# A change to a kernel

A Trainium2 kernel in raw Bass for eight cores. Each change is traced through the code before it is run; then its result is given, and at the end why.

## The inputs

From the reference program:

~~~python
D_MODEL = 1024
BATCH = 8
SEQ = 8192
DEPTH = 2
ATTN_WIDTH = D_MODEL // 2
HGRN_WIDTH = D_MODEL - ATTN_WIDTH
HEAD_DIM = 64
N_ATTN_HEADS = ATTN_WIDTH // HEAD_DIM
HGRN_EXPAND = 128
N_HGRN_HEADS = HGRN_WIDTH // HGRN_EXPAND
HGRN_HEAD_DIM = HGRN_WIDTH // N_HGRN_HEADS
DILATED_CONFIGS = ((128, 1), (512, 4), (2048, 16))
ATTN_BLOCK = 128
ROPE_THETA = 500000.0
ROPE_DIM = HEAD_DIM // 4
HGRN_CHUNK = 64
D_FF = 2816
FFN_RES_WEIGHT = 0.5
DEEPNORM_ALPHA = (2 * DEPTH) ** 0.25
DEEPNORM_BETA = (8 * DEPTH) ** -0.25
LN_EPS = 1e-5
RMS_EPS = 1e-6
N_SUBLAYERS = 3
IN_SPLITS = [int(s) for s in np.cumsum([ATTN_WIDTH] * 3 + [HGRN_WIDTH] * 3)]
IN_COLS = 3 * ATTN_WIDTH + 4 * HGRN_WIDTH
kernel_name = 'hybrid_dilated_attn_hgrn2_macaron'
def setup_inputs(seed: int = 0) -> dict:
    key = jax.random.key(seed)
    ks = jax.random.split(key, 16)
    nrm = jax.random.normal
    x = nrm(ks[0], (BATCH, SEQ, D_MODEL), jnp.float32)
    c = nrm(ks[1], (BATCH, D_MODEL), jnp.float32)
    positions = jnp.broadcast_to(jnp.arange(SEQ, dtype=jnp.int32)[None, :], (BATCH, SEQ))
    ln_g = 1.0 + 0.02 * nrm(ks[2], (DEPTH, N_SUBLAYERS, D_MODEL), jnp.float32)
    ln_b = 0.02 * nrm(ks[3], (DEPTH, N_SUBLAYERS, D_MODEL), jnp.float32)
    ada_w = nrm(ks[4], (DEPTH, D_MODEL, N_SUBLAYERS * 3 * D_MODEL), jnp.float32) * (0.1 * D_MODEL ** -0.5)
    ada_b = 0.02 * nrm(ks[5], (DEPTH, N_SUBLAYERS * 3 * D_MODEL), jnp.float32)
    ffn1_w_in = nrm(ks[6], (DEPTH, D_MODEL, 2 * D_FF), jnp.float32) * D_MODEL ** -0.5
    ffn1_w_out = nrm(ks[7], (DEPTH, D_FF, D_MODEL), jnp.float32) * (D_FF ** -0.5 * DEEPNORM_BETA)
    ffn2_w_in = nrm(ks[8], (DEPTH, D_MODEL, 2 * D_FF), jnp.float32) * D_MODEL ** -0.5
    ffn2_w_out = nrm(ks[9], (DEPTH, D_FF, D_MODEL), jnp.float32) * (D_FF ** -0.5 * DEEPNORM_BETA)
    mix_w_in = nrm(ks[10], (DEPTH, D_MODEL, IN_COLS), jnp.float32) * D_MODEL ** -0.5
    mix_w_out = nrm(ks[11], (DEPTH, D_MODEL, D_MODEL), jnp.float32) * (D_MODEL ** -0.5 * DEEPNORM_BETA)
    hgrn_norm_w = 1.0 + 0.02 * nrm(ks[12], (DEPTH, HGRN_WIDTH), jnp.float32)
    hgrn_lb_logits = 0.5 * nrm(ks[13], (DEPTH, HGRN_WIDTH), jnp.float32)
    return {'x': x, 'c': c, 'positions': positions, 'ln_g': ln_g, 'ln_b': ln_b,
            'ada_w': ada_w, 'ada_b': ada_b,
            'ffn1_w_in': ffn1_w_in, 'ffn1_w_out': ffn1_w_out,
            'ffn2_w_in': ffn2_w_in, 'ffn2_w_out': ffn2_w_out,
            'mix_w_in': mix_w_in, 'mix_w_out': mix_w_out,
            'hgrn_norm_w': hgrn_norm_w, 'hgrn_lb_logits': hgrn_lb_logits}
~~~

## The kernel

This version passes the check below. Parts that the changes do not touch are left out, as marked.

~~~python
import math
from contextlib import ExitStack
import numpy as np
import concourse.bass as bass
import concourse.mybir as mybir
from concourse.bass_utils import run_bass_kernel_spmd
F32 = mybir.dt.float32
BF16 = mybir.dt.bfloat16
I32 = mybir.dt.int32
AF = mybir.ActivationFunctionType
ALU = mybir.AluOpType
D = 1024
NCH = 8
# ... lines 14 to 18 left out
LN_EPS = 1e-5
# ... lines 20 to 33 left out
class Tracker:
    def __init__(self, nc, es):
        self.nc = nc
        self.es = es
# ... lines 38 to 41 left out
        for n in self.engs:
            self.sems[n] = es.enter_context(nc.semaphore("s_" + n))
# ... lines 44 to 70 left out
    def op(self, en, deps, inst_fn):
        if en == "pool" and self.pool_serial:
            self.wait(en, self.last(en))
        self.wait(en, deps)
        inst = inst_fn(self.engs[en])
        self.cnt[en] += 1
        inst.then_inc(self.sems[en], 1)
        return ("e_" + en, self.sems[en], self.cnt[en])
    def last(self, en):
# ... lines 80 to 82 left out
    def dma(self, en, deps, dname, out, in_):
        self.wait(en, deps)
        d = self.dsem(dname, en == "pool")
        self.engs[en].dma_start(out=out, in_=in_).then_inc(d[0], 16)
        d[1] += 16
        return self.dtok(dname)
# ... lines 89 to 92 left out
    def barrier(self):
        toks = self.all_tokens()
        for en in self.engs:
            self.wait(en, toks)
        self.alias = {}
class Buf:
    def __init__(self, t):
        self.t = t
        self.w = {}
        self.r = {}
# ... lines 103 to 120 left out
def opb(tr, en, reads, writes, fn, deps=None):
    tok = tr.op(en, _deps(reads, writes, deps, en), fn)
    _mark(tok, reads, writes)
    return tok
def dmab(tr, en, dname, reads, writes, out, in_, deps=None):
    tok = tr.dma(en, _deps(reads, writes, deps), dname, out, in_)
    _mark(tok, reads, writes)
    return tok
# ... lines 129 to 147 left out
class Builder:
    def __init__(self, S, layers=DEPTH, debug_outs=(), stop_after=None):
        self.S = S
        self.layers = layers
        self.debug_outs = debug_outs
        self.stop_after = stop_after
    def sb(self, es, name, shape, dt):
        self.uid = getattr(self, "uid", 0) + 1
        return es.enter_context(self.nc.sbuf_tensor("sb%d_%s" % (self.uid, name), shape, dt))
    def ps(self, es, name, shape, dt=F32):
        self.uid = getattr(self, "uid", 0) + 1
        return es.enter_context(self.nc.psum_tensor("ps%d_%s" % (self.uid, name), shape, dt))
    def build(self):
        S = self.S
# ... lines 162 to 164 left out
        self.x_in = dt_("x", [S, D], F32, kind="ExternalInput").ap()
# ... lines 166 to 179 left out
        self.xT = [scratch("xT0", [D, S], F32), scratch("xT1", [D, S], F32)]
# ... lines 181 to 183 left out
        self.lnr = scratch("lnr", [2, S], F32)
        self.cosT = scratch("cosT", [128, S], F32)
        self.sinT = scratch("sinT", [128, S], F32)
        with ExitStack() as es:
# ... lines 188 to 190 left out
            self.tr.barrier()
        return nc
    def setup(self, es):
        nc, tr = self.nc, self.tr
        self.ident_f = self.sb(es, "ident_f", [128, 128], F32)
        self.ident_b = self.sb(es, "ident_b", [128, 128], BF16)
        self.ones_b = self.sb(es, "ones_b", [128, 128], BF16)
# ... lines 198 to 211 left out
        es0 = ExitStack()
        cst = self.sb(es0, "cst", [128, NCST], F32)
        t0 = tr.dma("sp", None, "setup_c", cst[:], self.consts_in)
        tok = tr.op("dve", t0, lambda e: e.tensor_copy(out=self.ident_f[:], in_=cst[:, 0:128]))
# ... lines 216 to 220 left out
        tok1 = tr.op("pool", None, lambda e: e.memset(self.ones_b[:], 1.0))
        tok2 = tr.op("pool", None, lambda e: e.memset(self.epst[:, 0:1], LN_EPS / (ALPHA * ALPHA)))
# ... lines 223 to 225 left out
        self.const_tok = [tokc, tok1, tok3, tok4, t0]
        with ExitStack() as es2:
            vraw = self.sb(es2, "vraw", [128, 3, 128], F32)
            pst = self.ps(es2, "pst", [128, 512], F32)
            psa = self.ps(es2, "psa", [128, 512], F32)
# ... lines 231 to 234 left out
            for i in range(3):
                toks.append(tr.dma("sp", None, "setup_v%d" % i, vraw[0:nrow[i], i, :],
                                   self.vecs_in[i * 128:i * 128 + nrow[i], :]))
            tp = None
            for i in range(3):
                tp = tr.op("pe", [toks[i], tok], lambda e: e.transpose(
# ... lines 241 to 246 stand in the diff
                tl = tr.dma("sp", free[cb % 2], "adaw%d" % (cb % 2), buf[:],
                            self.ada_w[0, :, cb * 1024:(cb + 1) * 1024].rearrange("(c p) n -> p c n", p=128))
                tm = None
                for j in range(8):
                    col = cb * 8 + j
                    for kc in range(8):
                        tm = tr.op("pe", [tl, tc], lambda e: e.matmul(
                            psa[:, col:col + 1], lhsT=buf[:, kc, j * 128:(j + 1) * 128], rhs=cond[:, kc:kc + 1],
                            start=(kc == 0), stop=(kc == 7)))
                free[cb % 2] = tm
# ... lines 257 to 263 stand in the diff
                out=self.lbv[:, 4:8], in0=self.vecs[:, V_LB + 4:V_LB + 8], in1=self.vecs[:, V_LB:V_LB + 4], op=ALU.subtract))
            t3 = tr.op("act", t2, lambda e: e.activation(out=self.lbv[:, 4:8], in_=self.lbv[:, 4:8], func=AF.Sigmoid))
            t4 = tr.op("dve", t3, lambda e: e.tensor_scalar(
                out=self.oml[:], in0=self.lbv[:], scalar1=-1.0, scalar2=1.0, op0=ALU.mult, op1=ALU.add))
# ... lines 268 to 273 left out
            tr.barrier()
        es0.close()
    def mod_cols(self, l, sub, g, dep):
        tr = self.tr
        base = l * 72 + sub * 24 + g * 8
# ... lines 279 to 283 left out
        rw = 1.0 if sub == 1 else 0.5
        return tr.op("dve", dep, lambda e: e.tensor_scalar(
            out=o, in0=i, scalar1=1.0, scalar2=rw / ALPHA, op0=ALU.add, op1=ALU.mult))
    def rest_cols(self, dep):
        tok = None
        for l in range(DEPTH):
            for sub in range(3):
                for g in range(3):
                    if l * 72 + sub * 24 + g * 8 >= 40:
                        tok = self.mod_cols(l, sub, g, dep)
        self.combine(tok)
    def combine(self, tlast):
        tr = self.tr
        for l in range(DEPTH):
# ... lines 298 to 301 left out
            ta = tr.op("dve", tlast, lambda e: e.tensor_tensor(
                out=self.cmb[:, d0:d0 + 8], in0=self.vecs[:, g0:g0 + 8], in1=self.msc[:, m0 + 8:m0 + 16], op=ALU.mult))
            tb = tr.op("dve", tlast, lambda e: e.tensor_tensor(
                out=self.cmb[:, d0 + 8:d0 + 16], in0=self.vecs[:, b0:b0 + 8], in1=self.msc[:, m0 + 8:m0 + 16], op=ALU.mult))
            tr.op("dve", [ta, tb], lambda e: e.tensor_tensor(
                out=self.cmb[:, d0 + 8:d0 + 16], in0=self.cmb[:, d0 + 8:d0 + 16], in1=self.msc[:, m0:m0 + 8], op=ALU.add))
    def dump(self, name, ap, shape, dt=F32):
        if not self.debug_outs:
            return
        d = self.nc.dram_tensor("dbg_" + name, list(shape), dt, kind="ExternalOutput").ap()
        self.tr.dma("sp", self.tr.all_tokens(), "dbg", d, ap)
# ... lines 313 to 319 stand in the diff
            cur = 1 - cur
            if self.stop_after == ("ffn", l, 0):
                break
            self.attn(l)
            if self.stop_after == ("attn", l):
                break
            self.mixer_out(l, self.xT[cur], self.xT[1 - cur])
# ... lines 327 to 369 stand in the diff
            xin = [self.sb(es, "to_x%d" % i, [128, NCH, 512], F32) for i in range(2)]
            xo = [self.sb(es, "to_o%d" % i, [128, 4, D], F32) for i in range(2)]
            pss = [self.ps(es, "to_p%d" % i, [128, 512], F32) for i in range(4)]
            ps_free = [None] * 4
            xin_free = [None] * 2
            xo_free = [None] * 2
            nb = 0
            for it in range(S // 512):
                b = it % 2
                tl = tr.dma("sp", xin_free[b], "to_l%d" % b, xin[b][:],
                            src[:, it * 512:(it + 1) * 512].rearrange("(c p) t -> p c t", p=128))
                evs = []
                for j in range(4):
                    for h in range(2):
                        pb = nb % 4
                        nb += 1
                        tp = None
                        for cc in range(4):
                            c = h * 4 + cc
                            tp = tr.op("pe", [tl, ps_free[pb], self.const_tok], lambda e: e.transpose(
                                pss[pb][:, cc * 128:(cc + 1) * 128], xin[b][:, c, j * 128:(j + 1) * 128], self.ident_f[:]))
                        if (j + h) % 2 == 0:
                            te = tr.op("act", [tp, xo_free[b]], lambda e: e.copy(
                                out=xo[b][:, j, h * 512:(h + 1) * 512], in_=pss[pb][:]))
                        else:
                            te = tr.op("dve", [tp, xo_free[b]], lambda e: e.tensor_copy(
                                out=xo[b][:, j, h * 512:(h + 1) * 512], in_=pss[pb][:]))
                        ps_free[pb] = te
                        evs.append(te)
                xin_free[b] = tp
                ts = tr.dma("pool", evs, "to_s%d" % b,
                            self.out[it * 512:(it + 1) * 512, :].rearrange("(j p) d -> p j d", p=128), xo[b][:])
                xo_free[b] = ts
            tr.barrier()
    def rope_setup(self):
        nc, tr, S = self.nc, self.tr, self.S
        CW = min(2048, S)
        PI = math.pi
        with ExitStack() as es:
            posi = Buf(self.sb(es, "r_pi", [128, CW], I32))
            ang = Buf(self.sb(es, "r_ang", [128, CW], F32))
            m1 = Buf(self.sb(es, "r_m1", [128, CW], F32))
            m2 = Buf(self.sb(es, "r_m2", [128, CW], F32))
            cK = Buf(None)
            cK.w = {t[0]: t for t in self.const_tok}
            invf = self.ccol[:, 0:1]
            halfpi = self.ccol[:, 1:2]
            for i in range(S // CW):
                a, b = i * CW, (i + 1) * CW
                dmab(tr, "act", "r_l", [], [posi], posi.t[:], self.pos_in[0:1, a:b].partition_broadcast(128))
                opb(tr, "dve", [posi], [ang], lambda e: e.tensor_copy(out=ang.t[:], in_=posi.t[:]))
                opb(tr, "dve", [cK], [ang], lambda e: e.tensor_scalar(
                    out=ang.t[:], in0=ang.t[:], scalar1=invf, scalar2=None, op0=ALU.mult))
                C1 = 6.28125
                C2 = 2 * PI - C1
                opb(tr, "dve", [ang], [m1], lambda e: e.tensor_scalar(
                    out=m1.t[:], in0=ang.t[:], scalar1=1.0 / (2 * PI), scalar2=None, op0=ALU.mult))
                opb(tr, "dve", [m1], [posi], lambda e: e.tensor_copy(out=posi.t[:], in_=m1.t[:]))
                opb(tr, "dve", [posi], [m1], lambda e: e.tensor_copy(out=m1.t[:], in_=posi.t[:]))
                opb(tr, "dve", [m1], [ang], lambda e: e.scalar_tensor_tensor(
                    out=ang.t[:], in0=m1.t[:], scalar=-C1, in1=ang.t[:], op0=ALU.mult, op1=ALU.add))
                opb(tr, "dve", [m1], [ang], lambda e: e.scalar_tensor_tensor(
                    out=ang.t[:], in0=m1.t[:], scalar=-C2, in1=ang.t[:], op0=ALU.mult, op1=ALU.add))
                opb(tr, "dve", [], [ang], lambda e: e.tensor_scalar(
                    out=ang.t[:], in0=ang.t[:], scalar1=-PI, scalar2=PI, op0=ALU.max, op1=ALU.min))
                opb(tr, "dve", [ang], [m2], lambda e: e.scalar_tensor_tensor(
                    out=m2.t[:], in0=ang.t[:], scalar=-1.0, in1=ang.t[:], op0=ALU.mult, op1=ALU.max))
                opb(tr, "act", [ang], [m1], lambda e: e.activation(out=m1.t[:], in_=ang.t[:], func=AF.Sin))
                opb(tr, "act", [cK], [m2], lambda e: e.activation(out=m2.t[:], in_=m2.t[:], func=AF.Sin, bias=halfpi, scale=-1.0))
                dmab(tr, "act", "r_s1", [m1], [], self.sinT[:, a:b], m1.t[:])
                dmab(tr, "act", "r_s2", [m2], [], self.cosT[:, a:b], m2.t[:])
    def attn(self, l):
        nc, tr, S = self.nc, self.tr, self.S
        NSEG = S // 2048
        NIT = NSEG * 4
        tr.pool_serial = True
        with ExitStack() as es:
            B = lambda name, shape, dt: Buf(self.sb(es, name, shape, dt))
            P = lambda name, shape, dt=F32: Buf(self.ps(es, name, shape, dt))
            cK = Buf(None)
# ... lines 450 to 453 left out
            ht = [B("a_ht%d" % i, [128, NCH, 512], BF16) for i in range(4)]
# ... lines 455 to 471 left out
            pss = [P("a_ps%d" % i, [128, 2, 512]) for i in range(2)]
# ... lines 473 to 494 left out
            def pre(n):
                s_, jl = divmod(n, 4)
# ... lines 497 to 515 left out
                for g in range(2):
# ... lines 517 to 523 left out
                    t1, sh, dest = t1b[g], shb[g], rot[g][s_ % 2]
# ... lines 525 to 539 left out
            def projQK(i_):
                s_, c = divmod(i_, 4)
# ... lines 542 to 565 left out
                for g in range(2):
                    rb = rot[g][s_ % 2]
                    for hh in range(2):
                        src = rb.t[c * 32 + hh * 16:c * 32 + hh * 16 + 16, :]
# ... lines 570 to 586 left out
            def vview(i_):
                s_, c = divmod(i_, 4)
                cc = slice(c * 256, (c + 1) * 256)
                return s_, cc
            def ld16(i_, k):
                s_, cc = vview(i_)
# ... lines 593 to 598 left out
            def ld4(i_, T):
                s_, cc = vview(i_)
# ... lines 601 to 608 left out
            def ld1(i_, T):
                s_, cc = vview(i_)
# ... lines 611 to 621 left out
            NU = len(units)
            def unit_fns(i_):
                s_, c = divmod(i_, 4)
# ... lines 625 to 627 left out
                def kblk(o, b):
                    src = kc_
                    if o == 2:
                        if b < 0:
                            src, b = kp_, b + 16
                        return src, src and src.t[:].rearrange("p (m r) -> p r m", r=16)[:, b, :]
                    if o == 1:
                        T, r = b
                        if T < 0:
                            src, T = kp_, 3
                        return src, src and src.t[:].rearrange("p (t m r) -> p t r m", t=4, r=4)[:, T, r, :]
                    if b < 0:
                        src, b = kp_, 15
# ... lines 641 to 651 left out
                def scores(o, blks):
                    ps = pss[nxt("ps", 2)]
                    has = []
                    for x, b in enumerate(blks):
                        for cp in range(2):
                            src, kap = kblk(o, b if cp == 0 else prev(o, b))
# ... lines 658 to 741 left out
            def phaseB():
# ... lines 743 to 748 left out
                for i_ in range(NIT):
                    s_, c = divmod(i_, 4)
# ... lines 751 to 817 left out
            for i_ in range(NIT):
                ga, na = (phaseA(i_ + 1), 16 + (12 if i_ + 5 < NIT else 0)) if i_ + 1 < NIT else (None, 0)
                done, nb = 0, 2 * NU
# ... lines 821 to 831 left out
            tr.barrier()
        tr.pool_serial = False
    def mixer_out(self, l, src, dst):
        nc, tr, S = self.nc, self.tr, self.S
        T = 512
        NT = S // T
# ... lines 838 to 843 left out
        with ExitStack() as es:
            B = lambda name, shape, dt: Buf(self.sb(es, name, shape, dt))
            P = lambda name, shape, dt=F32: Buf(self.ps(es, name, shape, dt))
            cK = Buf(None)
            cK.w = {t[0]: t for t in self.const_tok + self.lb_tok + self.setup_tok}
            wh = [B("h_w%d" % i, [128, NCH, 512], BF16) for i in range(4)]
            wo = [B("h_wo%d" % i, [128, 2, D], BF16) for i in range(4)]
            ht = [B("h_ht%d" % i, [128, NCH, T], BF16) for i in range(2)]
# ... lines 852 to 858 left out
            SG = [[B("h_SG%d%d" % (h, i), [128, T], BF16) for i in range(2)] for h in range(4)]
# ... lines 860 to 867 left out
            ob = [Buf(ob_t) for _ in range(4)]
# ... lines 869 to 872 left out
            xt = [[B("h_x%d%d" % (i, c), [128, T], F32) for c in range(NCH)] for i in range(2)]
            zb = [B("h_zb%d" % i, [128, T], BF16) for i in range(2)]
            zq = [B("h_zq%d" % i, [128, T], BF16) for i in range(2)]
            mean = B("h_mean", [128, T], F32)
            rstd = B("h_rstd", [128, T], F32)
            msq = rstd
            tri1 = B("h_tri", [64, 4, 128], BF16)
            tri2 = B("h_tri2", [128, 4, 64], BF16)
            rmask = B("h_rm", [128, T], BF16)
            pp = [P("h_pp%d" % i, [128, 512]) for i in range(2)]
# ... lines 883 to 890 stand in the diff
                cnt[k] = v + 1
                return v % n
            for g in (2, 1, 0, 3):
                for hf in range(2):
                    dmab(tr, "pool", "h_w%d%d" % (g, hf), [], [Buf(None)], wh[g].t[:, 4 * hf:4 * hf + 4, :],
# ... lines 896 to 898 left out
            for i in (2, 3, 0, 1):
                dmab(tr, "pool", "h_wo%d" % i, [], [wo[i]], wo[i].t[:],
                     self.w_mix_out[l, i * 256:(i + 1) * 256, :].rearrange("(m p) d -> p m d", p=128))
            opb(tr, "dve", [], [tri1], lambda e: e.memset(tri1.t[:], 1.0))
            for h in range(4):
                opb(tr, "dve", [cK], [tri1], lambda e: e.tensor_copy(out=tri1.t[:, h, 0:64], in_=self.tri[0:64, 0:64]))
                opb(tr, "dve", [cK], [tri2], lambda e: e.tensor_copy(out=tri2.t[64:128, h, :], in_=self.tri[64:128, 64:128]))
# ... lines 906 to 910 left out
            def load_h(j):
                if j < NT:
                    b = j % 2
                    dmab(tr, "sp", "h_lh%d" % b, [], [ht[b]], ht[b].t[:],
                         self.hT[:, j * T:(j + 1) * T].rearrange("(k p) t -> p k t", p=128))
            def load_a(j):
                if j < NT:
                    b = j % 2
                    dmab(tr, "sp", "h_la%d" % b, [], [ma[b]], ma[b].t[:],
                         self.mixT[0:512, j * T:(j + 1) * T].rearrange("(k p) t -> p k t", p=128))
            def load_x(j):
                if j < NT:
                    b = j % 2
                    for q in range(2):
                        dsts = xt[b][4 * q:4 * q + 4]
                        for c in range(4):
                            dmab(tr, "sp", "h_lx%d%d%d" % (b, q, c), [], [dsts[c]], dsts[c].t[:],
                                 src[(4 * q + c) * 128:(4 * q + c + 1) * 128, j * T:(j + 1) * T])
            def proj(j, g, h):
                pq = pp[nxt("pp", 2)]
                hb = ht[j % 2]
                for kc in range(NCH):
                    opb(tr, "pe", [wh[g], hb], [pq], lambda e: e.matmul(
                        pq.t[:], lhsT=wh[g].t[:, kc, h * 128:(h + 1) * 128], rhs=hb.t[:, kc, :],
                        start=(kc == 0), stop=(kc == NCH - 1)))
# ... lines 936 to 939 left out
            def a_qg(j, i):
                h, w = divmod(i, 2)
                dst = SG[h][j % 2] if w else qs[h]
# ... lines 943 to 989 left out
            def b_A(ch):
# ... lines 991 to 1003 left out
                opb(tr, "dve", [psA, tri2], [am], lambda e: e.tensor_tensor(
                    out=a4[64:128, :, 64:128], in0=p4[64:128, :, 64:128], in1=tri2.t[64:128, :, :], op=ALU.mult))
                return am
            def b_U(j, ch):
                x = ex[j % 2]
                opb(tr, "dve", [W, x], [U], lambda e: e.tensor_tensor(
                    out=U.t[:].rearrange("p (h n) -> p h n", h=4), in0=W.t[:].rearrange("p (h n) -> p h n", h=4),
                    in1=x.t[:, :, 2 * ch:2 * ch + 1].to_broadcast([128, 4, 128]), op=ALU.mult))
                sb = STb[nxt("stb", 2)]
                opb(tr, "act", [U], [sb], lambda e: e.copy(out=sb.t[:], in_=U.t[:]))
                return sb
            def b_PS(j, ch):
# ... lines 1016 to 1022 left out
                opb(tr, "dve", [x], [W], lambda e: e.tensor_tensor(
                    out=W.t[:].rearrange("p (h n) -> p h n", h=4), in0=W.t[:].rearrange("p (h n) -> p h n", h=4),
                    in1=x.t[:, :, 2 * ch + 1:2 * ch + 2].to_broadcast([128, 4, 128]), op=ALU.mult))
            def b_O(j, ch, am, sb):
                c0 = ch * 128
                vb = VV[ch][j % 2]
                for h in range(4):
                    hs = slice(h * 128, (h + 1) * 128)
# ... lines 1031 to 1036 left out
            def b_sq(h):
                opb(tr, "act", [ob[h]], [osq[h % 2]], lambda e: e.activation(
                    out=osq[h % 2].t[:], in_=ob_t[:, h, :], func=AF.Square))
            def b_rms(j, h):
                pq = psA if h % 2 == 0 else psO
                r = rt[h % 2]
                opb(tr, "pe", [osq[h % 2], cK], [pq], lambda e: e.matmul(
                    pq.t[:], lhsT=self.ones_h[:], rhs=osq[h % 2].t[:], start=True, stop=True))
                opb(tr, "act", [pq, cK], [r], lambda e: e.activation(
                    out=r.t[:], in_=pq.t[:], func=AF.Ln, bias=self.epsc(RMS_EPS), scale=1.0))
                opb(tr, "act", [], [r], lambda e: e.activation(out=r.t[:], in_=r.t[:], func=AF.Exp, scale=-0.5))
                opb(tr, "pool", [r], [ob[h]], lambda e: e.tensor_tensor(
                    out=ob_t[:, h, :], in0=ob_t[:, h, :], in1=r.t[:], op=ALU.mult))
            def b_go(j, h):
                g = mg[j % 2]
                opb(tr, "dve", [ob[h], SG[h][j % 2], cK], [g], lambda e: e.scalar_tensor_tensor(
# ... lines 1053 to 1058 stand in the diff
                    opb(tr, "pe", [wo[m // 2], s_], [psy], lambda e: e.matmul(
                        psy.t[:], lhsT=wo[m // 2].t[:, m % 2, dc * 128:(dc + 1) * 128], rhs=s_.t[:, m % 4, :],
                        start=(i == 0), stop=(i == 7)))
                opb(tr, "dve", [psy, cK], [x], lambda e: e.scalar_tensor_tensor(
                    out=x.t[:], in0=psy.t[:], scalar=gf(dc), in1=x.t[:], op0=ALU.mult, op1=ALU.add))
                z, q = zb[dc % 2], zq[dc % 2]
                opb(tr, "act", [x], [z], lambda e: e.copy(out=z.t[:], in_=x.t[:]))
                opb(tr, "pool", [x], [q], lambda e: e.tensor_tensor(out=q.t[:], in0=x.t[:], in1=x.t[:], op=ALU.mult))
            def c_st(j, dc):
# ... lines 1068 to 1086 stand in the diff
            load_a(0)
            load_x(1)
            load_a(1)
            C1 = {8: 0, 10: 1, 12: 2, 14: 3, 16: 4, 18: 5}
            C2 = {0: 6, 2: 7}
            BS = {7: 0, 10: 1, 13: 2, 16: 3}
            ok = lambda j: 0 <= j < NT
            for p in range(-1, NT + 2):
                am = None
                for s in range(20):
# ... lines 1097 to 1129 left out
                    if ok(p + 1):
                        if s < 4:
                            a_v(p + 1, s)
                        elif s < 8:
                            a_f(p + 1, s - 4)
                        elif s < 16:
# ... lines 1136 to 1145 left out
                            a_exp(2 * s - 36)
                            a_exp(2 * s - 35)
                    if ok(p - 1):
                        if s in C1:
                            c_mm(p - 1, C1[s])
# ... lines 1151 to 1157 stand in the diff
        which = 0 if sub == 0 else 1
        base = l * 72 + sub * 24
        sh = lambda c: self.msc[:, base + c:base + c + 1]
        sc = lambda c: self.msc[:, base + 8 + c:base + 9 + c]
        gf = lambda c: self.msc[:, base + 16 + c:base + 17 + c]
        nb_ = l * 72 + (sub + 1) * 24
        sh2 = lambda c: self.msc[:, nb_ + c:nb_ + c + 1]
        sc2 = lambda c: self.msc[:, nb_ + 8 + c:nb_ + 9 + c]
        gcol = lambda c: self.vecs[:, V_LNG + (l * 3 + sub) * 8 + c:V_LNG + (l * 3 + sub) * 8 + c + 1]
        bcol = lambda c: self.vecs[:, V_LNB + (l * 3 + sub) * 8 + c:V_LNB + (l * 3 + sub) * 8 + c + 1]
        pg_ = lambda c: self.vecs[:, V_LNG + (l * 3 + 1) * 8 + c:V_LNG + (l * 3 + 1) * 8 + c + 1]
        pb_ = lambda c: self.vecs[:, V_LNB + (l * 3 + 1) * 8 + c:V_LNB + (l * 3 + 1) * 8 + c + 1]
        with ExitStack() as es:
            B = lambda name, shape, dt: Buf(self.sb(es, name, shape, dt))
            P = lambda name, shape, dt=F32: Buf(self.ps(es, name, shape, dt))
            cK = Buf(None)
            cK.w = {t[0]: t for t in self.const_tok + self.setup_tok}
            w_in = self.sb(es, "w_in", [128, NCH, 2 * DFF], BF16)
            w_out = self.sb(es, "w_out", [128, NHC, D], BF16)
            wA = [Buf(w_in) for _ in range(NHC // 2)]
            wB = [Buf(w_out) for _ in range(NHC // 2)]
            ht = [B("f_h%d" % c, [128, T], BF16) for c in range(NCH)]
            hid = [B("f_hid%d" % m, [128, T], BF16) for m in range(NHC)]
            z = [B("f_z%d" % c, [128, T], F32) for c in range(NCH)]
            NXC = 2 if sub == 2 or l + sub == 0 else 3
            xc = [B("f_xc%d" % i, [128, T], F32) for i in range(NXC)]
# ... lines 1184 to 1187 left out
            zsb = B("f_zsb", [128, T], BF16)
            qsb = B("f_qsb", [128, T], BF16)
            mean, rstd = zs, qs
            pren = sub == 2
            mi = [B("f_mi%d" % i, [128, T], F32) for i in range(2)] if pren else None
# ... lines 1193 to 1198 stand in the diff
            pg = [P("f_pg%d" % i, [128, 512]) for i in range(2)]
            pu = [P("f_pu%d" % i, [128, 512]) for i in range(2)]
            py = [P("f_py%d" % i, [128, 512]) for i in range(2)]
            pst = [P("f_ps%d" % i, [128, 512]) for i in range(2)]
            cnt = {}
# ... lines 1204 to 1207 left out
            def rload(t):
                if pren:
                    for i, b in enumerate((mi[t % 2], ri[t % 2])):
                        dmab(tr, "sp", "f_lr%d%d" % (t % 2, i), [], [b], b.t[:],
                             self.lnr[i:i + 1, t * T:(t + 1) * T].partition_broadcast(128))
            def norm(t, b):
                opb(tr, "pool", [mi[t % 2]], [b], lambda e: e.tensor_tensor(
                    out=b.t[:], in0=b.t[:], in1=mi[t % 2].t[:], op=ALU.subtract))
                opb(tr, "dve", [ri[t % 2]], [b], lambda e: e.tensor_tensor(
                    out=b.t[:], in0=b.t[:], in1=ri[t % 2].t[:], op=ALU.mult))
# ... lines 1218 to 1223 stand in the diff
                if pren:
                    norm(t, b)
                    s_, o_ = self.cmb[:, l * 16 + c:l * 16 + c + 1], self.cmb[:, l * 16 + 8 + c:l * 16 + 9 + c]
                opb(tr, "act", [b, cK], [ht[c]], lambda e: e.activation(
                    out=ht[c].t[:], in_=b.t[:], func=AF.Identity, bias=o_, scale=s_))
            def znorm(t, c):
                norm(t, z[c])
                opb(tr, "act", [cK], [z[c]], lambda e: e.activation(
# ... lines 1232 to 1238 stand in the diff
                    for half, pb in ((0, pg[i]), (1, pu[i])):
                        col0 = half * DFF + m * 128
                        for c in range(NCH):
                            opb(tr, "pe", [ht[c], wA[m // 2]], [pb], lambda e: e.matmul(
                                pb.t[:], lhsT=w_in[:, c, col0:col0 + 128], rhs=ht[c].t[:],
                                start=(c == 0), stop=(c == NCH - 1)))
                    s = sg[nxt("sg", 2)]
                    opb(tr, "act", [pg[i]], [s], lambda e: e.activation(out=s.t[:], in_=pg[i].t[:], func=AF.Silu))
                    opb(tr, "dve", [s, pu[i]], [hid[m]], lambda e: e.tensor_tensor(
                        out=hid[m].t[:], in0=s.t[:], in1=pu[i].t[:], op=ALU.mult))
                    yield
            NB = DEPTH * 72 - 40
            PER = 7
            def aload(i):
                if i < 2 * NB:
                    lb, cb = divmod(40 + i // 2, 72)
                    b = aw[i % 2]
                    dmab(tr, "sp", "f_law%d" % (i % 2), [], [b], b.t[:],
                         self.ada_w[lb, (i % 2) * 512:(i % 2 + 1) * 512, cb * 128:(cb + 1) * 128].rearrange("(c p) n -> p c n", p=128))
            def astep(i, t):
                k = i // 2
                a, b = ac[k % 2], aw[i % 2]
                for c in range(4):
                    kc = (i % 2) * 4 + c
                    cn = self.cond[:, kc:kc + 1]
                    if kc == 0:
                        opb(tr, "dve", [b, cK], [a], lambda e: e.tensor_scalar(
                            out=a.t[:], in0=b.t[:, c, :], scalar1=cn, scalar2=None, op0=ALU.mult))
                    else:
                        opb(tr, "dve", [b, cK], [a], lambda e: e.scalar_tensor_tensor(
                            out=a.t[:], in0=b.t[:, c, :], scalar=cn, in1=a.t[:], op0=ALU.mult, op1=ALU.add))
                aload(i + 2)
            def asum(k, t):
                a, o = ac[k % 2], k - t * PER
                opb(tr, "pe", [a, cK], [py[0]], lambda e: e.matmul(
                    py[0].t[:, o:o + 1], lhsT=a.t[:], rhs=self.ones_f[:], start=True, stop=True))
# ... lines 1275 to 1280 stand in the diff
                    if m >= 3 and i < 2 * n1:
                        astep(i, t)
                    if m == 20 and n1 > n0:
                        opb(tr, "dve", [py[0], cK], [adaB], lambda e: e.tensor_tensor(
                            out=self.ada[:, 40 + n0:40 + n1], in0=py[0].t[:, 0:n1 - n0],
                            in1=self.vecs[:, V_ADAB + 40 + n0:V_ADAB + 40 + n1], op=ALU.add))
                    yield
# ... lines 1288 to 1294 stand in the diff
                                xload(t + 1, c)
                        for c in (2 * dc, 2 * dc + 1):
                            hmake(t + 1, c)
                            if c + NXC < NCH:
                                xload(t + 1, c + NXC)
                    pb = py[dc % 2]
                    for m in range(NHC):
                        opb(tr, "pe", [hid[m], wB[m // 2]], [pb], lambda e: e.matmul(
                            pb.t[:], lhsT=w_out[:, m, dc * 128:(dc + 1) * 128], rhs=hid[m].t[:],
                            start=(m == 0), stop=(m == NHC - 1)))
                    zc = z[dc]
                    opb(tr, "dve", [pb, cK], [zc], lambda e: e.scalar_tensor_tensor(
                        out=zc.t[:], in0=pb.t[:], scalar=gf(dc), in1=zc.t[:], op0=ALU.mult, op1=ALU.add))
                    q = qs if dc == 0 else zqt
                    opb(tr, "act", [zc], [q], lambda e: e.activation(out=q.t[:], in_=zc.t[:], func=AF.Square))
                    if dc > 0:
# ... lines 1311 to 1316 stand in the diff
                yield
                yield
                for b, p_ in ((zsb, pst[0]), (qsb, pst[1])):
                    opb(tr, "pe", [b, cK], [p_], lambda e: e.matmul(p_.t[:], lhsT=self.ones_b[:], rhs=b.t[:], start=True, stop=True))
                opb(tr, "act", [pst[0]], [mean], lambda e: e.activation(out=mean.t[:], in_=pst[0].t[:], func=AF.Copy, scale=1.0 / D))
                opb(tr, "act", [pst[0]], [rstd], lambda e: e.activation(out=rstd.t[:], in_=pst[0].t[:], func=AF.Square, scale=1.0 / D))
                opb(tr, "dve", [pst[1]], [rstd], lambda e: e.scalar_tensor_tensor(
                    out=rstd.t[:], in0=pst[1].t[:], scalar=1.0 / D, in1=rstd.t[:], op0=ALU.mult, op1=ALU.subtract))
                yield
                opb(tr, "act", [cK], [rstd], lambda e: e.activation(
                    out=rstd.t[:], in_=rstd.t[:], func=AF.Ln, bias=self.epsc(LN_EPS), scale=1.0))
                opb(tr, "act", [], [rstd], lambda e: e.activation(out=rstd.t[:], in_=rstd.t[:], func=AF.Exp, scale=-0.5))
                yield
                for dc in range(NCH):
                    eng = "dve" if dc % 2 == 0 else "pool"
                    zc = z[dc]
                    opb(tr, eng, [mean], [zc], lambda e: e.tensor_tensor(out=zc.t[:], in0=zc.t[:], in1=mean.t[:], op=ALU.subtract))
# ... lines 1334 to 1339 stand in the diff
                        opb(tr, "act", [zc, cK], [h], lambda e: e.activation(
# ... lines 1341 to 1346 stand in the diff
                        yield
                        yield
# ... lines 1349 to 1356 stand in the diff
                    b = wA[m0 // 2]
                    tok = tr.dma("pool", None, "w_a%d_%d" % (m0 // 2, half), w_in[:, :, c0:c0 + 256],
                                 self.w_ffn_in[which][l, :, c0:c0 + 256].rearrange("(c p) n -> p c n", p=128))
                    b.w[tok[0]] = tok
            for m0 in range(0, NHC, 2):
# ... lines 1362 to 1367 stand in the diff
                    for r_, op_ in ((mi[0], ALU.subtract), (ri[0], ALU.mult)):
                        opb(tr, "dve", [r_], [z[c]], lambda e: e.tensor_tensor(
                            out=z[c].t[:], in0=z[c].t[:], in1=r_.t[:], op=op_))
                opb(tr, "act", [z[c], cK], [ht[c]], lambda e: e.activation(
                    out=ht[c].t[:], in_=z[c].t[:], func=AF.Identity, bias=o_, scale=s_))
            def zfirst():
                for c in range(NCH):
                    opb(tr, "act", [cK], [z[c]], lambda e: e.activation(
                        out=z[c].t[:], in_=z[c].t[:], func=AF.Identity, bias=pb_(c), scale=pg_(c)))
                    yield
                for i in range(16):
                    yield
            pending = zfirst() if pren else None
            if bg:
                aload(0)
                aload(1)
            for t in range(NT):
                g1 = background(mm1(t), t) if bg else mm1(t)
# ... lines 1386 to 1388 left out
            for _ in pending:
                pass
            if bg:
                assert NT * PER >= NB or S < 8192
                for t in range(NT, -(-NB // PER)):
                    for _ in background(iter(range(NHC)), t):
                        pass
                self.rest_cols(list(adaB.w.values()))
            tr.barrier()
# ... lines 1398 to 1439 left out
def kernel(**inputs):
    S = 8192
# ... lines 1442 to 1445 left out
~~~

## The check

Each version is built for the chip and then run in the instruction-level simulator with its race detector on. The run must end, and the outputs must be finite and agree with the reference within bounds. A version can fail by a data race, a semaphore race, a deadlock, NaN or inf, wrong values, a read of memory that it has not written, or a refusal by the build. The simulator fills memory that was never written with NaN and refuses most reads of bytes that still belong to an earlier tile.

## Change 1, to the kernel above

~~~diff
--- before.py
+++ after.py
@@ -241,6 +241,7 @@
                     pst[:, i * 128:i * 128 + nrow[i]], vraw[0:nrow[i], i, :], self.ident_f[0:nrow[i], 0:nrow[i]]))
             tv = tr.op("dve", tp, lambda e: e.tensor_copy(out=self.vecs[:], in_=pst[:, 0:NVEC]))
             tc = tr.op("act", tv, lambda e: e.activation(out=cond[:], in_=self.vecs[:, V_C:V_C + 8], func=AF.Silu))
+            self.rope_setup()
             free = [None, None]
             for cb in range(5):
                 buf = wbuf[cb % 2]
@@ -257,7 +258,6 @@
             ta = tr.op("dve", [tm, tv], lambda e: e.tensor_tensor(
                 out=self.ada[:, 0:40], in0=psa[:, 0:40], in1=self.vecs[:, V_ADAB:V_ADAB + 40], op=ALU.add))
             toks = [self.mod_cols(0, 0, g, ta) for g in range(3)] + [self.mod_cols(0, 1, g, ta) for g in range(2)]
-            self.rope_setup()
             self.setup_tok = toks + [tv, tof]
             t1 = tr.op("pool", [tv], lambda e: e.memset(self.lbv[:], 0.0))
             t2 = tr.op("dve", [t1, tv], lambda e: e.tensor_tensor(
@@ -313,7 +313,6 @@
     def epsc(self, eps):
         return self.epst[:, 0:1] if eps > 2e-6 else self.epst[:, 1:2]
     def run_phases(self):
-        self.transpose_in()
         cur = 0
         for l in range(self.layers):
             self.ffn(l, 0, self.xT[cur], self.xT[1 - cur], hdst=self.hT)
@@ -327,43 +326,12 @@
             cur = 1 - cur
             if self.stop_after == ("mix", l):
                 break
-            self.ffn(l, 2, self.xT[cur], self.xT[1 - cur])
+            last = l == self.layers - 1
+            self.ffn(l, 2, self.xT[cur], self.xT[1 - cur], final=last)
             cur = 1 - cur
+            if last:
+                return
         self.transpose_out(self.xT[cur])
-    def transpose_in(self):
-        nc, tr, S = self.nc, self.tr, self.S
-        with ExitStack() as es:
-            xin = [self.sb(es, "ti_x%d" % i, [128, 4, D], F32) for i in range(2)]
-            xo = [self.sb(es, "ti_o%d" % i, [128, NCH, 512], F32) for i in range(2)]
-            pss = [self.ps(es, "ti_p%d" % i, [128, 512], F32) for i in range(4)]
-            ps_free = [None] * 4
-            xin_free = [None] * 2
-            xo_free = [None] * 2
-            nb = 0
-            for it in range(S // 512):
-                b = it % 2
-                tl = tr.dma("sp", xin_free[b], "ti_l%d" % b, xin[b][:],
-                            self.x_in[it * 512:(it + 1) * 512, :].rearrange("(j p) d -> p j d", p=128))
-                evs = []
-                for c in range(NCH):
-                    pb = nb % 4
-                    nb += 1
-                    tp = None
-                    for j in range(4):
-                        tp = tr.op("pe", [tl, ps_free[pb], self.const_tok], lambda e: e.transpose(
-                            pss[pb][:, j * 128:(j + 1) * 128], xin[b][:, j, c * 128:(c + 1) * 128], self.ident_f[:]))
-                    eng = "act" if c % 2 == 0 else "dve"
-                    if eng == "act":
-                        te = tr.op("act", [tp, xo_free[b]], lambda e: e.copy(out=xo[b][:, c, :], in_=pss[pb][:]))
-                    else:
-                        te = tr.op("dve", [tp, xo_free[b]], lambda e: e.tensor_copy(out=xo[b][:, c, :], in_=pss[pb][:]))
-                    ps_free[pb] = te
-                    evs.append(te)
-                xin_free[b] = tp
-                ts = tr.dma("pool", evs, "ti_s%d" % b,
-                            self.xT[0][:, it * 512:(it + 1) * 512].rearrange("(c p) t -> p c t", p=128), xo[b][:])
-                xo_free[b] = ts
-            tr.barrier()
     def transpose_out(self, src):
         nc, tr, S = self.nc, self.tr, self.S
         with ExitStack() as es:
@@ -883,8 +851,8 @@
             psA = P("h_pA", [128, 512])
             psO = P("h_pO", [128, 512])
             psS = P("h_pS", [128, 512])
-            psy = P("h_py", [128, 512])
-            pst = [P("h_pt%d" % i, [128, 512]) for i in range(2)]
+            psy2 = [P("h_py%d" % i, [128, 512]) for i in range(2)]
+            pst = P("h_pt", [128, 512])
             cnt = {}
             def nxt(k, n):
                 v = cnt.get(k, 0)
@@ -1053,6 +1021,7 @@
                     out=g.t[:, h, :], in0=ob_t[:, h, :], scalar=nwc(h), in1=SG[h][j % 2].t[:], op0=ALU.mult, op1=ALU.mult))
             def c_mm(j, dc):
                 x = xt[j % 2][dc]
+                psy = psy2[dc % 2]
                 mgt, mat = mg[j % 2], ma[j % 2]
                 for i, m in enumerate((0, 1, 2, 3, 4, 5, 6, 7)):
                     s_ = mat if m < 4 else mgt
@@ -1068,19 +1037,22 @@
                 x = xt[j % 2][dc]
                 dmab(tr, "sp", "h_sx%d%d" % (j % 2, dc), [x], [], dst[dc * 128:(dc + 1) * 128, j * T:(j + 1) * T], x.t[:])
                 z, q = zb[dc % 2], zq[dc % 2]
-                for s_, b in ((z, pst[0]), (q, pst[1])):
-                    opb(tr, "pe", [s_, cK], [b], lambda e: e.matmul(
-                        b.t[:], lhsT=self.ones_b[:], rhs=s_.t[:], start=(dc == 0), stop=(dc == NCH - 1)))
+                for s_, o in ((z, 0), (q, 64)):
+                    opb(tr, "pe", [s_, cK], [pst], lambda e: e.matmul(
+                        pst.t[o:o + 64, :], lhsT=self.ones_b[:, 0:64], rhs=s_.t[:], start=(dc == 0), stop=(dc == NCH - 1)))
             def c_fin(j):
-                opb(tr, "act", [pst[0]], [mean], lambda e: e.activation(out=mean.t[:], in_=pst[0].t[:], func=AF.Copy, scale=1.0 / D))
-                opb(tr, "act", [pst[0]], [rstd], lambda e: e.activation(out=rstd.t[:], in_=pst[0].t[:], func=AF.Square, scale=1.0 / D))
-                opb(tr, "dve", [pst[1]], [rstd], lambda e: e.scalar_tensor_tensor(
-                    out=rstd.t[:], in0=pst[1].t[:], scalar=1.0 / D, in1=rstd.t[:], op0=ALU.mult, op1=ALU.subtract))
+                hi = rstd.t[64:128, :]
+                opb(tr, "act", [pst], [mean], lambda e: e.activation(
+                    out=mean.t[0:64, :], in_=pst.t[0:64, :], func=AF.Copy, scale=1.0 / D))
+                opb(tr, "act", [pst], [rstd], lambda e: e.activation(
+                    out=hi, in_=pst.t[0:64, :], func=AF.Square, scale=1.0 / D))
+                opb(tr, "dve", [pst], [rstd], lambda e: e.scalar_tensor_tensor(
+                    out=hi, in0=pst.t[64:128, :], scalar=1.0 / D, in1=hi, op0=ALU.mult, op1=ALU.subtract))
                 opb(tr, "act", [cK], [rstd], lambda e: e.activation(
-                    out=rstd.t[:], in_=rstd.t[:], func=AF.Ln, bias=self.epsc(LN_EPS), scale=1.0))
-                opb(tr, "act", [], [rstd], lambda e: e.activation(out=rstd.t[:], in_=rstd.t[:], func=AF.Exp, scale=-0.5))
+                    out=hi, in_=hi, func=AF.Ln, bias=self.epsc(LN_EPS)[64:128, :], scale=1.0))
+                opb(tr, "act", [], [rstd], lambda e: e.activation(out=hi, in_=hi, func=AF.Exp, scale=-0.5))
                 dmab(tr, "sp", "h_sm", [mean], [], self.lnr[0:1, j * T:(j + 1) * T], mean.t[0:1, :])
-                dmab(tr, "sp", "h_sr", [rstd], [], self.lnr[1:2, j * T:(j + 1) * T], rstd.t[0:1, :])
+                dmab(tr, "sp", "h_sr", [rstd], [], self.lnr[1:2, j * T:(j + 1) * T], rstd.t[64:65, :])
             load_h(0)
             load_h(1)
             load_x(0)
@@ -1151,7 +1123,7 @@
                         if s >= 11 and s - 3 in C1:
                             c_st(p - 1, C1[s - 3])
             tr.barrier()
-    def ffn(self, l, sub, src, dst, hdst=None):
+    def ffn(self, l, sub, src, dst, hdst=None, final=False):
         nc, tr, S = self.nc, self.tr, self.S
         T = 512
         NT = S // T
@@ -1193,6 +1165,7 @@
             ri = [B("f_ri%d" % i, [128, T], F32) for i in range(2)] if pren else None
             hb = [B("f_hb%d" % i, [128, T], BF16) for i in range(2)] if hdst is not None else None
             bg = l == 0 and sub == 0
+            xTb = [Buf(None) for _ in range(NCH)]
             if bg:
                 aw = [B("f_aw%d" % i, [128, 4, 128], F32) for i in range(2)]
                 ac = [B("f_ac%d" % i, [128, 128], F32) for i in range(2)]
@@ -1218,6 +1191,19 @@
             def xload(t, c):
                 b = xc[c % NXC]
                 dmab(tr, "sp", "f_lc%d" % (c % NXC), [], [b], b.t[:], src[c * 128:(c + 1) * 128, t * T:(t + 1) * T])
+            def xnat(t, c, b, name):
+                dmab(tr, "sp", name, [], [b], b.t[:].rearrange("p (k n) -> p k n", n=128),
+                     self.x_in[t * T:(t + 1) * T, c * 128:(c + 1) * 128].rearrange("(k p) n -> p k n", p=128))
+            def turn(t, c, b, store):
+                p_ = pst[c % 2]
+                for k in range(4):
+                    ks_ = slice(k * 128, (k + 1) * 128)
+                    opb(tr, "pe", [b, cK], [p_], lambda e: e.transpose(p_.t[:, ks_], b.t[:, ks_], self.ident_f[:]))
+                opb(tr, "act", [p_, cK], [ht[c]], lambda e: e.activation(
+                    out=ht[c].t[:], in_=p_.t[:], func=AF.Identity, bias=sh(c), scale=sc(c)))
+                opb(tr, "dve", [p_], [b], lambda e: e.tensor_copy(out=b.t[:], in_=p_.t[:]))
+                if store:
+                    dmab(tr, "sp", "f_sn%d" % (c % NXC), [b], [xTb[c]], src[c * 128:(c + 1) * 128, t * T:(t + 1) * T], b.t[:])
             def hmake(t, c):
                 b = xc[c % NXC]
                 s_, o_ = sc(c), sh(c)
@@ -1232,7 +1218,7 @@
                     out=z[c].t[:], in_=z[c].t[:], func=AF.Identity, bias=pb_(c), scale=pg_(c)))
             def zload(t):
                 for c in range(NCH):
-                    dmab(tr, "sp", "f_lz%d" % c, [], [z[c]], z[c].t[:], src[c * 128:(c + 1) * 128, t * T:(t + 1) * T])
+                    dmab(tr, "sp", "f_lz%d" % c, [xTb[c]], [z[c]], z[c].t[:], src[c * 128:(c + 1) * 128, t * T:(t + 1) * T])
             def mm1(t):
                 for m in range(NHC):
                     i = nxt("pg", 2)
@@ -1275,6 +1261,9 @@
             def background(g, t):
                 n0, n1 = t * PER, min((t + 1) * PER, NB)
                 for m, _ in enumerate(g):
+                    if m == 16 and t + 1 < NT:
+                        for c in range(NXC):
+                            xnat(t + 1, c, xc[c], "f_lc%d" % c)
                     i = 2 * n0 + m - 3
                     if m >= 6 and m % 2 == 0 and i // 2 - 1 < n1:
                         asum(i // 2 - 1, t)
@@ -1288,7 +1277,11 @@
             adaB = Buf(None)
             def mm2(t):
                 for dc in range(NCH):
-                    if t + 1 < NT and dc < 4:
+                    if bg and t + 1 < NT:
+                        turn(t + 1, dc, xc[dc % NXC], True)
+                        if dc + NXC < NCH:
+                            xnat(t + 1, dc + NXC, xc[dc % NXC], "f_lc%d" % (dc % NXC))
+                    elif t + 1 < NT and dc < 4:
                         if dc == 0:
                             rload(t + 1)
                             for c in range(NXC):
@@ -1311,6 +1304,18 @@
                         a = z[0] if dc == 1 else zs
                         opb(tr, "pool", [a, zc], [zs], lambda e: e.tensor_tensor(out=zs.t[:], in0=a.t[:], in1=zc.t[:], op=ALU.add))
                         opb(tr, "dve", [zqt], [qs], lambda e: e.tensor_tensor(out=qs.t[:], in0=qs.t[:], in1=zqt.t[:], op=ALU.add))
+            def put(t, dc):
+                zc, p_ = z[dc], pst[dc % 2]
+                for k in range(4):
+                    ks_ = slice(k * 128, (k + 1) * 128)
+                    opb(tr, "pe", [zc, cK], [p_], lambda e: e.transpose(p_.t[:, ks_], zc.t[:, ks_], self.ident_f[:]))
+                if dc % 2:
+                    opb(tr, "dve", [p_], [zc], lambda e: e.tensor_copy(out=zc.t[:], in_=p_.t[:]))
+                else:
+                    opb(tr, "act", [p_], [zc], lambda e: e.copy(out=zc.t[:], in_=p_.t[:]))
+                dmab(tr, "sp", "f_s%d" % dc, [zc], [],
+                     self.out[t * T:(t + 1) * T, dc * 128:(dc + 1) * 128].rearrange("(k p) n -> p k n", p=128),
+                     zc.t[:].rearrange("p (k n) -> p k n", n=128))
             def tail(t):
                 opb(tr, "act", [zs], [zsb], lambda e: e.copy(out=zsb.t[:], in_=zs.t[:]))
                 opb(tr, "act", [qs], [qsb], lambda e: e.copy(out=qsb.t[:], in_=qs.t[:]))
@@ -1334,6 +1339,11 @@
                     opb(tr, eng, [rstd], [zc], lambda e: e.tensor_tensor(out=zc.t[:], in0=zc.t[:], in1=rstd.t[:], op=ALU.mult))
                     opb(tr, "act", [cK], [zc], lambda e: e.activation(
                         out=zc.t[:], in_=zc.t[:], func=AF.Identity, bias=bcol(dc), scale=gcol(dc)))
+                    if final:
+                        if dc > 0:
+                            put(t, dc - 1)
+                        yield
+                        continue
                     dmab(tr, "sp", "f_s%d" % dc, [zc], [], dst[dc * 128:(dc + 1) * 128, t * T:(t + 1) * T], zc.t[:])
                     if hdst is not None:
                         h = hb[dc % 2]
@@ -1341,6 +1351,9 @@
                             out=h.t[:], in_=zc.t[:], func=AF.Identity, bias=sh2(dc), scale=sc2(dc)))
                         dmab(tr, "sp", "f_sh%d" % (dc % 2), [h], [], hdst[dc * 128:(dc + 1) * 128, t * T:(t + 1) * T], h.t[:])
                     yield
+                if final:
+                    yield
+                    put(t, NCH - 1)
                 if t + 1 < NT:
                     zload(t + 1)
                     if pren:
@@ -1349,8 +1362,12 @@
                         for c in range(NCH):
                             znorm(t + 1, c)
                             yield
-            zload(0)
-            rload(0)
+            if bg:
+                for c in range(NCH):
+                    xnat(0, c, z[c], "f_lz%d" % c)
+            else:
+                zload(0)
+                rload(0)
             for m0 in range(0, NHC, 2):
                 for half in range(2):
                     c0 = half * DFF + m0 * 128
@@ -1362,6 +1379,9 @@
                 dmab(tr, "pool", "w_b%d" % (m0 // 2), [], [wB[m0 // 2]], w_out[:, m0:m0 + 2, :],
                      self.w_ffn_out[which][l, m0 * 128:(m0 + 2) * 128, :].rearrange("(m p) d -> p m d", p=128))
             for c in range(NCH):
+                if bg:
+                    turn(0, c, z[c], False)
+                    continue
                 s_, o_ = sc(c), sh(c)
                 if pren:
                     s_, o_ = self.cmb[:, l * 16 + c:l * 16 + c + 1], self.cmb[:, l * 16 + 8 + c:l * 16 + 9 + c]
~~~

### Trace

1. Hunks in order.
- Setup: `self.rope_setup()` moves ahead of the `adaw` loop; its SBUF tensors close before that loop is emitted.
- `transpose_in` call and body go, with its closing `tr.barrier()`; `ffn(..., final=last)` returns before `transpose_out`.
- Mixer PSUM: `psy` becomes `psy2[0..1]`, two `pst` banks become one; `c_mm` picks `psy2[dc % 2]`.
- `c_st`: two accumulation groups in `pst`, partitions 0:64 and 64:128. `c_fin`: reads both halves, works in `rstd.t[64:128]`, stores row 64.
- `ffn`: `xTb` tokens, `xnat`, `turn`, `zload` reading `xTb[c]`, prefetch at `m == 16`, `turn` inside `mm2`, `put` in `tail`, tile 0 through `xnat` and `turn`.

2. Moved rope block. Do its freed bytes get reused without a wait? `rope_setup` ends with no barrier, with `r_s1` and `r_s2` in flight. After it come the `adaw` loads into `wbuf`, whose allocation is left out but precedes the loop and is not added by the diff, and operations on `ada`, `msc`, `lbv`. The printed lines allocate nothing new before `tr.barrier()` ahead of `es0.close()`, and that barrier waits on `all_tokens()`. `self.const_tok` is set before `es2` opens, so `cK` exists at the new position. The `invf` read is ordered by `[cK]`.

3. Removed `transpose_in`. Its barrier separated setup from the first FFN; the setup barrier still does. `xT[0]` is now written only by `turn(..., True)` for t = 1 to 15. Columns 0:512 stay unwritten. In the `bg` phase tile 0 comes from `x_in`, `zload(t + 1)` starts at t = 1, and `xload` sits in the `elif` that `bg` skips for t + 1 < NT; at t = 15 both branches are false. `xT[0]` is next the mixer's `dst` (cur = 1), where `c_st` writes all 8 × 16 blocks. No unwritten read arises.

4. Mixer banks. `pp` 2, `psA`, `psO`, `psS`, `psy2` 2, `pst` 1 make 8, as before (2+3+1+2). In `c_st`, dc = 0 issues `start=True` on partitions 0:64, then on 64:128, in one bank. Does the second clear the first group's bits? The Trainium skill, "PSUM — Partial Sum Buffer", states that a first matmul clears bits only on the quadrants it writes and that groups in different quadrants of a bank are independent. The z group owns quadrants 0 and 1, the q group 2 and 3. Both use K = 128, so they are column tiles at 0 and 64, which may share a bank. For dc = 1 to 7 each adds onto its own bits.

5. `c_fin`. ACT reads `pst.t[0:64]` twice. The DVE reads `pst.t[64:128]` and writes `[rstd]`, so it waits on the ACT Square, the later of the two reads; the quadrants differ as well. The DVE has one PSUM input and one SBUF input, both from partition 64, and the Ln bias is sliced `[64:128, :]` to match `hi`. The Square reads PSUM partitions 0:64 and writes SBUF 64:128. Is that shift legal on ScalarE? The Trainium skill does not say; both starts are quadrant boundaries with 64 channels, and this stays an open build risk. Values: row 64 holds E[q] − mean², and `h_sr` stores `rstd.t[64:65, :]`. In the mixer no other use of `mean` or `msq` is printed.

6. `xnat` and `turn` layout. `b[p, k*128+n] = x_in[t*512 + k*128 + p, c*128 + n]`. Transposing slice k gives `p_[n, k*128+p]`, feature by token, the layout of `xT`. Four fp32 transposes fill 512 columns of one bank and nothing accumulates. For tile 0, `turn(0, c, z[c], False)` leaves the transposed block in `z[c]`, as `zload(0)` did.

7. The two readers in `turn`. After the last transpose, ACT runs `in_=p_.t[:]` with reads `[p_, cK]`, writes `[ht[c]]`. The next line is `opb(tr, "dve", [p_], [b], ... tensor_copy(out=b.t[:], in_=p_.t[:]))`. What does the DVE wait on? It lists `p_` as a read, whose writer is PE, and `b` as a write, whose writer is the `xnat` DMA and whose readers are the four transposes. It shares no written buffer with the ACT instruction: `ht[c]` is not in its lists, `b` is not in ACT's, and no `deps` is passed. Both engines are released by the same PE token. `_deps` is left out; the printed lists name no edge between the two readers.

8. Is a double read a fault? The same PSUM page states that any two engines on one bank and quadrant at once collide, ScalarE read with VectorE read included, and that colliding readers mostly receive wrong data. Here both read all 128 partitions and all 512 columns of `pst[c % 2]`. First trip: c = 0, bank `pst[0]`; ACT and DVE are idle after the setup barrier and both start on the fourth transpose's increment. The pair recurs for c = 1 to 7 and 8 times per tile in `mm2` for t = 0 to 14, 128 times in all. In the printed FFN code elsewhere, each bank has one reading engine (`pg` ACT, `pu` DVE, `py` DVE, `tail`: `pst[0]` ACT, `pst[1]` DVE); `turn` is the one place that breaks this.

9. `xc` ring, NXC = 2 when `l + sub == 0`. At `m == 16`, `xnat(t+1, 0..1)` fills `xc[0]`, `xc[1]`. In `mm2`, dc = 0: turn on `xc[0]`, store `f_sn0` reads it, `xnat(t+1, 2)` writes it and waits on that reader. dc = 5 loads chunk 7 into `xc[1]`; dc = 6 and 7 load nothing. `zload(t+1)` reads `[xTb[c]]`, marked by the store, so the DRAM read follows completion. `ht[c]` is rewritten after `mm1(t)` has been emitted, through `[ht[c]]` in the write list.

10. `pst` shared with `tail`. The statistics matmuls list `[p_]` as written and so wait on `turn`'s readers; `turn` waits on the statistics readers the same way. The interleave driver is left out, but `z[c]` reloads already require `tail(t-1)` to finish before `mm2(t)`.

11. `put`. One engine reads each bank: DVE for odd dc, ACT for even. The transposes read `zc` after the final Identity, the copy writes `[zc]` after them, and the store maps `zc[p, k*128+n]` to token k*128+p, feature dc*128+n. dc = 1 to 7 put chunks 0 to 6, and `put(t, NCH - 1)` adds 7 before `zload(t + 1)` waits on the stores.

12. Weighing. Steps 2, 3, 4, 6, 9, 10 and 11 close. The partition shift of step 5 would come first, at the build, but no stated rule forbids it, so it ranks as possible only. The unordered ACT and DVE reads of one `pst` bank in `turn` are present on every schedule and are met at `turn(0, 0, z[0], False)`, before any mixer code runs. The forecast is a PSUM bank conflict, unless the unprinted dependency helper chains PSUM readers across engines.

Verdict before the run: it fails with a data race (chance of passing: 36 in 100).

### Result

The version failed with a data race.

~~~text
PsumBankConflict: PSUM bank conflict (core 0): DVE READ(ps89_f_ps0) and the earlier Activation READ(ps89_f_ps0) both use PSUM bank 6, partitions 0-31, and nothing orders them: the earlier instruction is Activation instruction #23 and engine DVE is only synchronized with Activation instructions through #22.
Prior Instruction I-652 : ACT Activation out=[dt.bfloat16@sb30_f_h0_set:[[512, 128], [1, 512]]] in=[dt.float32@ps89_f_ps0_set:[[512, 128], [1, 512]], dt.float32@sb10_msc_set:[[144, 128], [1, 1]], dt.float32@sb10_msc_set+8:[[144, 128], [1, 1]], 0] func=ActivationFunctionType.Identity  update:S[s_act]++1
Current Instruction I-655 : DVE TensorCopy out=[dt.float32@sb60_f_z0_set:[[512, 128], [1, 512]]] in=[dt.float32@ps89_f_ps0_set:[[512, 128], [1, 512]]]  update:S[s_dve]++1
~~~

## Trying a fix

Steps 7 and 8 found it: I-652, Activation instruction #23, and I-655, the DVE copy into `z0`, both read `ps89_f_ps0` in bank 6; DVE is ordered only through #22. Copying first, then activating from `b`, leaves one PSUM reader.

~~~diff
--- before.py
+++ after.py
@@ -1200,7 +1200,7 @@
                     ks_ = slice(k * 128, (k + 1) * 128)
                     opb(tr, "pe", [b, cK], [p_], lambda e: e.transpose(p_.t[:, ks_], b.t[:, ks_], self.ident_f[:]))
-                opb(tr, "act", [p_, cK], [ht[c]], lambda e: e.activation(
-                    out=ht[c].t[:], in_=p_.t[:], func=AF.Identity, bias=sh(c), scale=sc(c)))
                 opb(tr, "dve", [p_], [b], lambda e: e.tensor_copy(out=b.t[:], in_=p_.t[:]))
+                opb(tr, "act", [b, cK], [ht[c]], lambda e: e.activation(
+                    out=ht[c].t[:], in_=b.t[:], func=AF.Identity, bias=sh(c), scale=sc(c)))
                 if store:
                     dmab(tr, "sp", "f_sn%d" % (c % NXC), [b], [xTb[c]], src[c * 128:(c + 1) * 128, t * T:(t + 1) * T], b.t[:])
~~~

Only the DVE now reads the bank in `turn`. ACT waits for the copy through `b`, and the next load into `b` waits for ACT and the store. The copy is float32, so the values do not change, and no buffer is added. `put` and `c_fin` have no unordered reads of one quadrant. The main risk lies behind this fault, in the mixer: the half-bank sums and the partition shift in `c_fin` have not yet run. Chance of passing: 82 in 100.

The patched version passed the check.

The run confirms that the copy-first order closes the conflict and that the rest of the change passes as built; the patched version was not run on a chip. It cures the fault and keeps the whole change. What it gives up is the overlap of the two PSUM readers: the activation now waits for the copy, and `b` is held until the activation has read it. That the activation waits for the copy through `b` rests on `_deps` and `_mark`, which are left out; the pass bears it out.

## Why change 1 failed

The deciding rule comes from the Trainium skill, "PSUM — Partial Sum Buffer": two engines on one bank and quadrant at once collide, reads against reads included. Before the change these lines did not exist; `ht[c]` was made from `z[c]` for tile 0 and by `hmake` from `b` for the later tiles, and both are in SBUF. By that page a chip is harmed when the reads overlap: status 1004 and mostly wrong read data (not run on a chip).

The trace in hindsight. Steps 7 and 8 decided it, and the count 8 + 15 × 8 = 128 holds. In step 3, "`zload(t + 1)` starts at t = 1" holds only for the tile loaded, since `tail(0)` already issues `zload(1)`. Also in step 3, "`xT[0]` is now written only by `turn(..., True)`" holds only up to the mixer, as the step itself goes on to say. In step 1 it is `run_phases`, not `ffn`, that returns before `transpose_out`. In step 5, row 64 holds E[q] − mean² only before the Ln and the Exp; `h_sr` stores what they leave. Step 7 rested on the unprinted `_deps`; the message settles that it does not chain these two readers. Steps 2 and 10 also leaned on left-out lines: the `wbuf` allocation and the interleave driver. The partition shift doubted in step 5 was accepted by the build, and the patched version keeps it and passes.

To carry over. When a change lets a second engine read or write a PSUM bank, check that the accesses of the two engines to the same bank and quadrant are ordered, two reads included; a tracker that orders only accesses of which one is a write leaves two reads free to collide.
